# A change to a kernel

A Trainium2 kernel in raw Bass. Each change is traced through the code before it is run; then its result is given, and at the end why.

## The inputs

From the reference program:

~~~python
D_MODEL = 1024
BATCH = 1
SEQ = 256
DEPTH = 2
DEC_BATCH = 8
DEC_SEQ = 4
PAST_LEN = 1024
PAGE_SIZE = 128
N_MIXERS = 2
N_ATTN_LAYERS = (DEPTH + 1) // 2
N_SGU_LAYERS = DEPTH // 2
N_HEADS = 8
QK_NOPE = 128
QK_ROPE = 64
V_HEAD = 128
Q_LORA = 384
KV_LORA = 256
ROPE_THETA = 10000.0
SOFTMAX_SCALE = (QK_NOPE + QK_ROPE) ** -0.5
QUERY_BLOCK = 128
SGU_CHUNK = 128
SGU_HALF = 3 * D_MODEL
SGU_GROUPS = 8
SGU_GROUP_DIM = SGU_HALF // SGU_GROUPS
N_EXPERT_GROUPS = 4
EXPERTS_PER_GROUP = 8
N_EXPERTS = N_EXPERT_GROUPS * EXPERTS_PER_GROUP
TOP_K_EXPERTS = 2
EXPERT_HIDDEN = 256
PLE_DIM = 256
RMS_EPS = 1e-6
LN_EPS = 1e-5
NEG_INF = -1e30
kernel_name = 'hybrid_mla_chunkgmlp_hmoe_step'
~~~

The reference program's inputs, by name, type and shape:

~~~text
x_prompt: float32 [1, 256, 1024]
x_sample: float32 [8, 4, 1024]
cache_ckv: float32 [1, 80, 128, 256]
cache_krope: float32 [1, 80, 128, 64]
page_table: int32 [8, 8]
p_prompt: float32 [2, 1, 256, 256]
p_sample: float32 [2, 8, 4, 256]
g_mix: float32 [2, 1024]
g_ffn: float32 [2, 1024]
g_ple: float32 [2, 1024]
g_final: float32 [1024]
mla_w_in: float32 [1, 1024, 704]
mla_g_q: float32 [1, 384]
mla_g_kv: float32 [1, 256]
mla_w_qb: float32 [1, 384, 1536]
mla_w_uk: float32 [1, 256, 8, 128]
mla_w_uv: float32 [1, 256, 8, 128]
mla_w_o: float32 [1, 1024, 1024]
sgu_w_in: float32 [1, 1024, 6144]
sgu_b_in: float32 [1, 6144]
sgu_g_v: float32 [1, 3072]
sgu_b_v: float32 [1, 3072]
sgu_w_s: float32 [1, 8, 128, 128]
sgu_b_s: float32 [1, 8, 128]
sgu_w_out: float32 [1, 3072, 1024]
moe_w_rg: float32 [2, 1024, 4]
moe_b_rg: float32 [2, 4]
moe_w_re: float32 [2, 1024, 32]
moe_b_re: float32 [2, 32]
moe_w_gate: float32 [2, 32, 1024, 256]
moe_w_up: float32 [2, 32, 1024, 256]
moe_w_down: float32 [2, 32, 256, 1024]
ple_w_proj: float32 [2, 256, 1024]
ple_w_gate: float32 [2, 1024, 1024]
~~~

## The kernel

This version passes the check below. Parts that the changes do not touch are left out, as marked.

~~~python
from contextlib import ExitStack
import numpy as np
import concourse.bass as bass
from concourse import mybir
FP = mybir.dt.float32
I32 = mybir.dt.int32
ACT = mybir.ActivationFunctionType
ALU = mybir.AluOpType
AX = mybir.AxisListType
P = 128
D, KD = 1024, 8
NP_, NS_ = 256, 32
T = NP_ + NS_
TOK = [(0, 128), (128, 128), (256, 32)]
H, DEC_B, DEC_S = 8, 8, 4
QL, KV, RO = 384, 256, 64
PAST, PAGE = 1024, 128
PAGES = PAST // PAGE
SCALE = (128 + 64) ** -0.5
FF, FT = 3072, 24
LAG, OUT_K = 7, 17
# ... lines 22 to 24 left out
PASSES = -(-T // WIN)
COLS = PASSES * PAIRS + 1
# ... lines 27 to 32 stand in the diff
S_GATE = [109, 246]
# ... lines 34 to 53 stand in the diff
    with ExitStack() as ctx:
        program(nc, io, ctx)
def program(nc, io, ctx):
    made = {}
    def sem(name):
        if name not in made:
            made[name] = ctx.enter_context(nc.semaphore(name))
        return made[name]
    def sb(name, shape, dt=FP):
        return ctx.enter_context(nc.sbuf_tensor(name + "_sb", shape, dt))
    ring_t = sb("ring", [P, RING * SLOT])
    h_t = sb("h", [P, KD, T])
    hn_t = sb("hn", [P, KD, T])
    const = sb("const", [P, N_CONST])
    par = sb("par", [P, N_PAR])
    w_r = sb("w_r", [P, 2, KD, G + NE])
    b_r = sb("b_r", [P, 2, G + NE])
    eps = sb("eps", [P, 3])
    std_t = sb("std", [P, T])
    rstd_t = sb("rstd", [P, T])
    ptab = sb("ptab", [1, DEC_B * PAGES], I32)
# ... lines 75 to 78 left out
    ps = ctx.enter_context(nc.psum_tensor("ps", [P, 8, 512], FP))
    ident, ones = const[:, C_ID:C_ID + P], const[:, C_ONE:C_ONE + P]
    class Area:
        def __init__(self):
            self.at = 0
        def take(self, n, parts=P):
            a = scr[0:parts, self.at:self.at + n]
            self.at += n
            assert self.at <= SCR, self.at
            return a
    A = Area()
# ... lines 90 to 96 stand in the diff
    s_p = A.take(2 * 384).rearrange("p (b n) -> p b n", b=2)
    p_p = A.take(2 * 384).rearrange("p (b n) -> p b n", b=2)
    pt_p = A.take(384)
    p_s = A.take(PAST + NS_)
    pt_s = A.take(9 * P).rearrange("p (g r) -> p g r", g=9)
    ola_s = A.take(KV)
    snew = A.take(NS_)
# ... lines 104 to 111 stand in the diff
    nmx = sm[:, 8:12].rearrange("p (u n) -> p u n", u=2)
    lsum = sm[:, 12:16].rearrange("p (u n) -> p u n", u=2)
# ... lines 114 to 125 left out
    M.at = FT * T
# ... lines 127 to 144 left out
    M.at = SCR - 5 * SLOT
# ... lines 146 to 153 left out
    R.at = SCR - 5 * SLOT + 3 * D
# ... lines 155 to 185 left out
    U.at = max(U.at, SCR - 5 * SLOT + 6 * D)
# ... lines 187 to 192 left out
    def bank(b, n=512):
        return ps[:, b, 0:n]
    def ring(s, at, n):
        o = (s % RING) * SLOT + at
        assert o + n <= RING * SLOT
        return ring_t[:, o:o + n]
    owed = [0]
    def owe(n):
        owed[0] += n
    def free_with(ins):
        if owed[0]:
            ins.then_inc(sem("slot_free"), owed[0])
            owed[0] = 0
        return ins
    def wait_slots(pe, s0, s1):
        for s in range(s0, s1):
            pos, n = slot_pos(s)
            pe.wait_ge(sem(f"slot_full{pos}"), 16 * n)
    block = ctx.enter_context(nc.Block())
    @block.sync
    def _(sp):
        stream = io["stream"]
        def load_slot(s):
# ... lines 216 to 242 stand in the diff
                for j in range(RING):
                    sp.wait_ge(sem("slot_free"), i * RING + (j + 1 - RING))
                    sp.dma_start(ring(j, 0, SLOT), stream[bass.ds(i * RING + j, 1)].rearrange("a p n -> (a p) n")
                                 ).then_inc(sem(f"slot_full{j}"), 16)
        load_rounds(2, S_SGU // RING)
        for s in range(S_SGU // RING * RING, S_SGU // RING * RING + RING):
            if s == S_GATE[0]:
                sp.wait_ge(sem("y12_in1"), 32)
                sp.wait_ge(sem("y12_in2"), 32)
# ... lines 252 to 262 left out
    def _(pool):
        def moe(L):
# ... lines 265 to 328 left out
            with pool.If(most > WIN):
# ... lines 330 to 335 left out
                for b in range(2):
                    pool.wait_ge(sem(f"y_put{L}_{b}"), 16 * (PASSES * PAIRS // 2))
                pool.memset(oh_last, 0.0).then_inc(sem(f"staged{L}"), 1)
                pool.wait_ge(sem(f"staged{L}"), 2 * (PASSES - 1) * PAIRS + 1)
            for b in range(2):
                pool.wait_ge(sem(f"x_got{L}_{b}"), 16 * (PAIRS // 2))
                pool.wait_ge(sem(f"y_put{L}_{b}"), 16 * (PAIRS // 2 - b))
            pool.wait_ge(sem("y_none"), 16 * (L + 1))
            for t, (t0, tn) in enumerate(TOK):
                for k in range(2):
                    pool.dma_start(y12[0:tn, k, t, :], y_rows[L][k * T + t0:k * T + t0 + tn, :]
                                   ).then_inc(sem(f"y12_in{t}"), 16)
        pool.wait_ge(sem("ptab_in"), 16)
# ... lines 349 to 361 stand in the diff
        moe(1)
        pool.wait_ge(sem("h_rstd"), 4)
        for k in range(1, KD, 2):
            pool.wait_ge(sem("h_gain"), 8 * H_STAGE["fin"] + k + 1)
# ... lines 366 to 386 stand in the diff
                act.wait_ge(sem("h_sum"), 8 * H_STAGE[name] + k - 1)
            nc.scalar.activation(sq_in[:, k % 2, :], h_t[:, k, :], ACT.Square).then_inc(sem("h_sq"), 1)
        def root_h(name):
# ... lines 390 to 423 stand in the diff
            if h >= 2:
                act.wait_ge(sem("pt_ps"), h - 1)
            nc.scalar.activation(p_p[:, u, 0:128], s_p[:, u, 0:128], ACT.Exp, bias=nmx[:, u, 0:1],
                                 scale=SCALE, accum_out=lsum[:, u, 0:1])
            nc.scalar.activation(p_p[:, u, 128:384], s_p[:, u, 128:384], ACT.Exp, bias=nmx[:, u, 1:2],
                                 scale=SCALE, accum_out=lsum[:, u, 1:2]).then_inc(sem("exp"), 1)
        def copy_pt(h):
            act.wait_ge(sem("pt_ps"), h + 1)
            nc.scalar.activation(pt_p[:, :], bank(2, 384), ACT.Copy).then_inc(sem("pt_sb"), 1)
# ... lines 433 to 438 left out
        def copy_pts(r):
            act.wait_ge(sem("s_pt_ps"), r + 1)
# ... lines 441 to 461 stand in the diff
                    act.wait_ge(sem("hr_ps"), 2 * L + half + 1)
                    nc.scalar.activation(hn_tok[0:tn, t, 512 * half:512 * half + 512], ps[0:tn, 4 + t, :], ACT.Copy
                                         ).then_inc(sem("hr_a"), 1)
            for k in range(KD):
# ... lines 466 to 468 left out
                if k == 0:
                    act.dma_start(pT, io["p"][:, L]).then_inc(sem("pT_in"), 16)
# ... lines 471 to 538 left out
        for t in range(FT):
            act.wait_ge(sem("z_r"), t + 1)
            nc.scalar.activation(vT[:, t % 2, :], vT[:, t % 2, :], ACT.Gelu_apprx_tanh,
                                 bias=par[:, B_IN + FT + t:B_IN + FT + t + 1]).then_inc(sem("z_sb"), 1)
        for t in range(FT):
            if t == 3:
                act.wait_ge(sem("v_mv"), 3)
                nc.scalar.activation(vst[:, 0:2, 0:1], mv[:, 0:2, 1:2], ACT.Sqrt, bias=eps[:, 1:2]).then_inc(sem("v_std"), 1)
                nc.scalar.activation(vst[0:NS_, 2, 0:1], mv[0:NS_, 2, 1:2], ACT.Sqrt, bias=eps[0:NS_, 1:2]).then_inc(sem("v_std"), 1)
            act.wait_ge(sem("z_r"), FT + t + 1)
            nc.scalar.activation(uT[:, t, :], uT[:, t, :], ACT.Gelu_apprx_tanh,
                                 bias=par[:, B_IN + t:B_IN + t + 1]).then_inc(sem("z_sb"), 1)
        act.wait_ge(sem("vs"), 1)
        act.dma_start(io["vs_out"], vsT).then_inc(sem("out"), 16)
        moe(1)
# ... lines 554 to 560 stand in the diff
        def link(ins):
# ... lines 562 to 576 stand in the diff
            if L == 0:
                dve.wait_ge(sem("wr_in"), 32)
                for j in range(2):
                    g0 = G_FFN[j]
                    nc.vector.tensor_tensor(w_r[:, j], w_r[:, j], bc(par[:, g0:g0 + KD].unsqueeze(2), [P, KD, G + NE]), ALU.mult
                                            ).then_inc(sem("scales"), 1)
                nc.vector.tensor_copy(tv[:, :, :, 0:2].rearrange("p k t v -> p t k v"),
                                      const[:, C_TV:C_TV + 12].rearrange("p (t k v) -> p t k v", t=3, k=2)).then_inc(sem("scales"), 1)
            nc.vector.memset(lgs[:, T:3 * P], 0.0).then_inc(sem("scales"), 1)
            nc.vector.memset(sq_sum[:, T:3 * P], 0.0).then_inc(sem("scales"), 1)
# ... lines 587 to 591 left out
        def sum_sq(name, k):
            dve.wait_ge(sem("h_sq"), 8 * H_STAGE[name] + k + 1)
            if k == 0:
                nc.vector.tensor_copy(sq_sum[:, 0:T], sq_in[:, 0, :]).then_inc(sem("h_sum"), 1)
            else:
                nc.vector.tensor_tensor(sq_sum[:, 0:T], sq_sum[:, 0:T], sq_in[:, k % 2, :], ALU.add
                                        ).then_inc(sem("h_sum"), 1)
            dve.wait_ge(sem("h_sum"), 8 * H_STAGE[name] + k + 1)
        def rstd(name):
            dve.wait_ge(sem("h_std"), H_STAGE[name] + 1)
            nc.vector.reciprocal(rstd_t[:, :], std_t[:, :]).then_inc(sem("h_rstd"), 1)
# ... lines 603 to 639 stand in the diff
            nc.vector.tensor_tensor(s_p[:, u, :], bank(u, 384), aconst[:, C_MSK:C_MSK + 384], ALU.add).then_inc(sem("masked"), 1)
            dve.wait_ge(sem("masked"), h + 1)
            link(nc.vector.tensor_reduce(mx[:, 0:1], s_p[:, u, 0:128], AX.X, ALU.max))
            link(nc.vector.tensor_reduce(mx[:, 1:2], s_p[:, u, 128:384], AX.X, ALU.max))
            nc.vector.tensor_scalar(nmx[:, u, :], mx, -SCALE, None, ALU.mult).then_inc(sem("nmax"), 1)
        def norm_prompt(h):
            u = h % 2
            dve.wait_ge(sem("exp"), h + 1)
            link(nc.vector.reciprocal(rl[:, u, :], lsum[:, u, :]))
            link(nc.vector.tensor_scalar(p_p[:, u, 0:128], p_p[:, u, 0:128], rl[:, u, 0:1], None, ALU.mult))
            nc.vector.tensor_scalar(p_p[:, u, 128:384], p_p[:, u, 128:384], rl[:, u, 1:2], None, ALU.mult).then_inc(sem("p_n"), 1)
# ... lines 651 to 653 left out
        def max_sample(r):
            dve.wait_ge(sem("s_ps"), r + 1)
            link(nc.vector.tensor_tensor(snew, ps[:, 6, 0:NS_], aconst[:, C_SMSK + NS_ * r:C_SMSK + NS_ * r + NS_], ALU.add))
            link(nc.vector.tensor_reduce(s_mx[:, 0:1], ps[:, 4:6, :], AX.XY, ALU.max))
            link(nc.vector.tensor_reduce(s_mx[:, 1:2], snew, AX.X, ALU.max))
            link(nc.vector.tensor_tensor(s_mx[:, 0:1], s_mx[:, 0:1], s_mx[:, 1:2], ALU.max))
            nc.vector.tensor_scalar(s_nmx, s_mx[:, 0:1], -SCALE, None, ALU.mult).then_inc(sem("s_nmax"), 1)
        def norm_sample(r):
            dve.wait_ge(sem("s_exp"), r + 1)
            link(nc.vector.tensor_tensor(s_l[:, 0:1], s_l[:, 0:1], s_l[:, 1:2], ALU.add))
            link(nc.vector.reciprocal(s_l[:, 1:2], s_l[:, 0:1]))
            nc.vector.tensor_scalar(p_s, p_s, s_l[:, 1:2], None, ALU.mult).then_inc(sem("s_pn"), 1)
        def take_pts(r):
            dve.wait_ge(sem("s_pt_ps"), r + 1)
            nc.vector.tensor_copy(pt_s[:, 4:8, :].rearrange("p g r -> p (g r)"), bank(5)).then_inc(sem("s_pt"), 1)
            nc.vector.tensor_copy(pt_s[0:NS_, 8, :], ps[0:NS_, 6, 0:P]).then_inc(sem("s_pt"), 1)
        def take_ola(r):
            dve.wait_ge(sem("s_o_ps"), r + 1)
            nc.vector.tensor_copy(ola_s, bank(7, KV)).then_inc(sem("s_ola"), 1)
        def take_ol(r):
            dve.wait_ge(sem("s_ot_ps"), r + 1)
            for c in range(2):
                nc.vector.tensor_copy(
# ... lines 677 to 707 stand in the diff
            add_h(m, bank(m % 4, T))
            dve.wait_ge(sem("h_upd"), m + 1)
# ... lines 710 to 890 left out
        for t, (t0, tn) in enumerate(TOK):
            for c in range(6):
                ins = nc.vector.bn_stats(bst[0:tn, 36 * t + 6 * c:36 * t + 6 * c + 6], v_tok[0:tn, t, 512 * c:512 * c + 512])
# ... lines 894 to 898 left out
        for t, (t0, tn) in enumerate(TOK):
# ... lines 900 to 902 left out
        for t in range(FT):
# ... lines 904 to 909 left out
            for c0, cn, r0 in ((0, P, 0), (P, P, 0), (2 * P, NS_, P)):
                ins = nc.vector.scalar_tensor_tensor(out=tm[:, c0:c0 + cn], in0=rs[:, g, r0:r0 + cn], scalar=bv,
# ... lines 912 to 920 left out
        nc.vector.tensor_tensor(vsT, vsT, bc(par[:, B_V:B_V + FT].unsqueeze(2), [P, FT, NS_]), ALU.add).then_inc(sem("vs"), 1)
        dve.wait_ge(sem("h_part"), 17)
        ffn_scales(1)
        for m in range(KD):
            dve.wait_ge(sem("h_part"), 16 + m + 1)
            add_h(m, bank((m + 1) % 4, T))
            dve.wait_ge(sem("h_upd"), 24 + m + 1)
            gain("ffn1", m, hn_t, G_FFN[1])
# ... lines 929 to 1019 stand in the diff
            for j in range(3):
                last = nc.tensor.transpose(ps[:, 2, j * P:(j + 1) * P], p_p[:, h % 2, j * P:(j + 1) * P], ident)
# ... lines 1022 to 1031 left out
            return qs[0:RO, 2, 4 * r + b, :] if c == 2 else qs[:, c, 4 * r + b, :]
        def s_chunk(r, cc):
            u = cc % 2
# ... lines 1035 to 1044 stand in the diff
                    last = mm(ps[32 * b:32 * b + 32, 4 + cc // 2, (cc % 2) * 256:(cc % 2) * 256 + 256],
                              q_of(r, b, c), mov, start=(c == 0), stop=(c == 2))
            last.then_inc(sem("key_free"), 1)
# ... lines 1048 to 1065 stand in the diff
                    last = mm(ps[32 * b:32 * b + 32, 7, 0:KV], pt_s[:, 2 * cc + g, 32 * b:32 * b + 32],
                              ring(j, (2 * b + g) * KV, KV), start=(cc == 0 and g == 0), stop=False)
            last.then_inc(sem("rows_free"), 1)
            if cc == 3:
                for b in range(4):
                    last = mm(ps[32 * b:32 * b + 32, 7, 0:KV], pt_s[0:NS_, 8, 32 * b:32 * b + 32], ckt[0:NS_, 2, :], start=False, stop=True)
                last.then_inc(sem("s_o_ps"), 1)
        def s_out(r):
            pe.wait_ge(sem("s_ola"), r + 1)
# ... lines 1075 to 1096 stand in the diff
        pe.wait_ge(sem("ol"), H)
        pe.wait_ge(sem("s_ol"), 4)
# ... lines 1099 to 1111 stand in the diff
            last = mm(ps[0:G + NE, 7, 0:T], w_r[:, L, k, :], h_t[:, k, :], start=(k == 0), stop=(k == KD - 1))
            if k == KD - 1:
# ... lines 1114 to 1139 left out
            pe.wait_ge(sem("scales"), 5 + 2 * L)
# ... lines 1141 to 1379 left out
        at = 0
        for m in range(4):
# ... lines 1382 to 1384 left out
            _, at = out_part(m, 0, OUT_K, at)
# ... lines 1386 to 1389 left out
        for m in range(KD):
            if m >= 4:
                pe.wait_ge(sem("h_upd"), 24 + m - 3)
            last, at = out_part(m, OUT_K if m < 4 else 0, FT, at)
# ... lines 1394 to 1398 left out
def _tiles(w, cols):
    k = w.shape[0] // P
    return np.concatenate([w[:, c].reshape(k, P, -1).transpose(1, 0, 2).reshape(P, -1) for c in cols], 1)
def _slots(a):
# ... lines 1403 to 1417 stand in the diff
    for L in range(2):
        parts.append(_slots(_tiles(i["ple_w_proj"][L], cols(D))))
# ... lines 1420 to 1432 left out
def _constants():
    c, ac = np.zeros((P, N_CONST), np.float32), np.zeros((P, N_ACONST), np.float32)
# ... lines 1435 to 1437 left out
    for at in (0, 2 * P):
        ac[:, C_MSK + at:C_MSK + at + P] = np.where(q <= r, 0, NEG)
    rb, rs_, key = r // 32, r % DEC_S, np.arange(NS_)[None, :]
    for rnd in range(2):
# ... lines 1442 to 1445 left out
    c[0:NS_, C_WSM:C_WSM + NS_] = ((r // DEC_S == q // DEC_S) & (r % DEC_S <= q % DEC_S))[0:NS_, 0:NS_]
    pos = np.concatenate([np.arange(NP_), np.tile(PAST + np.arange(DEC_S), DEC_B)]).astype(np.float32)
# ... lines 1448 to 1456 stand in the diff
            c[:, C_TV + 4 * t + 2 * k + 1] = k * T + P * t + np.arange(P) - OOB
    return c, ac
def _params(i):
    col = lambda v: v.reshape(-1, P).T
    return np.concatenate([col(v) for v in (
        i["g_mix"][0], i["g_mix"][1], i["g_ffn"][0], i["g_ffn"][1], i["g_ple"][0], i["g_ple"][1], i["g_final"],
        i["mla_g_q"][0], i["mla_g_kv"][0], i["sgu_b_in"][0], i["sgu_g_v"][0], i["sgu_b_v"][0])], 1)
def kernel(**inputs):
# ... lines 1465 to 1469 left out
    ckv, kr = i["cache_ckv"][0], i["cache_krope"][0]
    n_phys = ckv.shape[0]
# ... lines 1472 to 1477 left out
    arrays = {
# ... lines 1479 to 1490 left out
        "wss": np.tile(w_s[:, :DEC_S, :DEC_S].transpose(2, 0, 1), (DEC_B, 1, DEC_B)),
        "bs": np.broadcast_to(np.concatenate([b_s, np.tile(b_s[:, :DEC_S], (1, DEC_B))], 1), (P, 8, 160)),
# ... lines 1493 to 1495 left out
    io = {k: nc.dram_tensor(k, v.shape, mybir.dt.from_np(v.dtype), kind="ExternalInput").ap() for k, v in arrays.items()}
    outs = {"y_out": (P, KD, T), "ckv_out": (P, 2, T), "kr_out": (RO, T), "vs_out": (P, FT, NS_)}
    for k, shape in outs.items():
        io[k] = nc.dram_tensor(k, shape, FP, kind="ExternalOutput").ap()
    io["hn_rows"] = [nc.dram_tensor(f"hn_rows{L}", (T, D), FP).ap() for L in range(2)]
    io["y_rows"] = [nc.dram_tensor(f"y_rows{L}", (2 * T, D), FP).ap() for L in range(2)]
# ... lines 1502 to 1511 left out
~~~

## The check

Each version is built for the chip and then run in the instruction-level simulator with its race detector on. The run must end, and the outputs must be finite and agree with the reference within bounds. A version can fail by a data race, a semaphore race, a deadlock, NaN or inf, wrong values, a read of memory that it has not written, or a refusal by the build. The simulator fills memory that was never written with NaN and refuses most reads of bytes that still belong to an earlier tile.

## Change 1, to the kernel above

~~~diff
--- before.py
+++ after.py
@@ -27,6 +27,7 @@
 OOB = 9999.0
 NEG = -1e30
 SLOT, RING = 2048, 12
+ROW_POS = [0, 1, 2, 3, 4, 5, 6, 11]
 S_IN, S_QB, S_UK, S_UV, S_O = 0, 3, 6, 7, 8
 S_PROJ = [12, 149]
 S_MOE = [13, 150]
@@ -34,20 +35,20 @@
 S_SGU, S_OUT = 113, 137
 N_SLOTS = 250
 C_ID, C_ONE, C_LT, C_WM, C_WSM, C_IOTA, C_INV, C_TV = 0, 128, 256, 384, 512, 544, 672, 675
-N_CONST = 687
+C_MK = 687
+N_CONST = 689
 C_MSK, C_SMSK, C_COS, C_SIN = 0, 384, 448, 736
 N_ACONST = 1024
 G_MIX, G_FFN, G_PLE, G_FIN, G_Q, G_KV = [0, 8], [16, 24], [32, 40], 48, 56, 59
 B_IN, G_V, B_V = 61, 109, 133
 N_PAR = 157
-NORMS = [("mix0", 8), ("cq", 3), ("ckv", 2)]
-N_IDX = {name: n for n, (name, _) in enumerate(NORMS)}
-N_BASE = {name: sum(k for _, k in NORMS[:n]) for n, (name, _) in enumerate(NORMS)}
-N_K = dict(NORMS)
+Q_SEQ = [("n", 0), ("n", 1), ("n", 2), ("n", 3), ("r", 0), ("n", 4), ("r", 1), ("n", 5), ("r", 2), ("n", 6), ("r", 3), ("n", 7)]
+Q_AT = {tile: n + 1 for n, tile in enumerate(Q_SEQ)}
 NEXT = ["mix1", "fin"]
 H_STAGE = {"ffn0": 0, "ple0": 1, "mix1": 2, "ffn1": 3, "ple1": 4, "fin": 5}
 H_RSTD = {"ple0": 0, "mix1": 1, "ple1": 2, "fin": 3}
 PLE_BANK = (4, 5, 6, 0)
+QL_BANK = (6, 7, 4, 5)
 def slot_pos(s):
     return s % RING, s // RING + 1
 def build(nc, io):
@@ -90,7 +91,8 @@
     aconst = A.take(N_ACONST)
     cq = A.take(3 * T).rearrange("p (k t) -> p k t", k=3)
     ckvT = A.take(2 * T).rearrange("p (k t) -> p k t", k=2)
-    krT = A.take(T, RO)
+    kz = A.take(2 * T).rearrange("p (e t) -> p e t", e=2)
+    krn = A.take(NS_, RO)
     ckt = A.take(3 * KV).rearrange("p (t c) -> p t c", t=3)
     qn = A.take(H * T).rearrange("p (h t) -> p h t", h=H)
     ql = A.take(H * 2 * T).rearrange("p (h c t) -> p h c t", h=H, c=2)
@@ -104,8 +106,10 @@
     keys = A.take(2 * 4 * 2 * 384).rearrange("p (u b g n) -> p u b g n", u=2, b=4, g=2)
     rt = pt_s.rearrange("p g r -> p (g r)")[:, 0:2 * T].rearrange("p (a t) -> p a t", a=2)
     sm = A.take(32)
-    qr = hn_t[0:RO, :, :]
-    sq_a, sq_c = qn[:, 0:3, :], qn[:, 3:5, :]
+    rn = pt_s.rearrange("p g r -> p (g r)")[:, 2 * T:3 * T]
+    qr = hn_t[:, 0:H // 2, :]
+    flat = ql.rearrange("p h c t -> p (h c) t")
+    sq_x, araw, sq_a, sq_c = flat[:, 0:8, :], flat[:, 8:11, :], flat[:, 11:14, :], flat[:, 14:16, :]
     oT = qn
     qs = qn.rearrange("p h t -> p (h t)")[:, 0:3 * DEC_B * 32].rearrange("p (c b n) -> p c b n", c=3, b=DEC_B)
     mx, s_mx, s_nmx, s_l = sm[:, 0:2], sm[:, 2:4], sm[:, 4:5], sm[:, 5:7]
@@ -216,27 +220,31 @@
             pos, _ = slot_pos(s)
             if s >= RING:
                 sp.wait_ge(sem("slot_free"), s - RING + 1)
-            sp.dma_start(ring(pos, 0, SLOT), stream[s]).then_inc(sem(f"slot_full{pos}"), 16)
-        def load_keys(rnd, cc, u):
-            sp.wait_ge(sem("key_free"), cc * 2 + (4 * rnd + u + 1))
+            n = 512 if s == S_QB + 2 else SLOT
+            sp.dma_start(ring(pos, 0, n), stream[s][:, 0:n]).then_inc(sem(f"slot_full{pos}"), 16)
+        def load_keys(chunk):
+            u = chunk % 2
+            if chunk >= 2:
+                sp.wait_ge(sem("key_free"), chunk - 1)
             for b in range(4):
                 for pg in range(2):
-                    at = (4 * rnd + b) * PAGES + 2 * u + pg
-                    page = sp.value_load(ptab[0:1, bass.ds(cc * 4 + at, 1)], min_val=0,
-                                         max_val=io["n_phys"] - 1)
+                    at = (chunk // 4 * 4 + b) * PAGES + 2 * (chunk % 4) + pg
+                    page = sp.value_load(ptab[0:1, at:at + 1], min_val=0, max_val=io["n_phys"] - 1)
                     sp.dma_start(keys[:, u, b, pg, :],
                                  io["key_pages"][bass.ds(page, 1)].rearrange("a p n -> (a p) n")
                                  ).then_inc(sem(f"key_full{u}"), 16)
         sp.dma_start(h_t[:, :, :], io["x"]).then_inc(sem("x_in"), 16)
-        for s in range(RING):
+        for s in range(S_UK + 1):
             load_slot(s)
         sp.wait_ge(sem("ptab_in"), 16)
-        for rnd in range(2):
-            with sp.Fori(0, 2) as cc:
-                for u in range(2):
-                    load_keys(rnd, cc, u)
+        load_keys(0)
+        load_keys(1)
+        for s in range(S_UV, RING - 1):
+            load_slot(s)
+        for chunk in range(2, 8):
+            load_keys(chunk)
         sp.wait_ge(sem("rows_free"), 8)
-        for s in range(RING, 2 * RING):
+        for s in range(RING - 1, 2 * RING):
             load_slot(s)
         def load_rounds(r0, r1):
             with sp.Fori(r0, r1) as i:
@@ -349,13 +357,11 @@
         for c in range(8):
             if c < 7:
                 pool.wait_ge(sem("slot_free"), c + 1)
-            else:
-                pool.wait_ge(sem("rows_free"), 1)
             for b in range(4):
                 for pg in range(2):
                     at = (4 * (c // 4) + b) * PAGES + 2 * (c % 4) + pg
                     page = pool.value_load(ptab[0:1, at:at + 1], min_val=0, max_val=io["n_phys"] - 1)
-                    pool.dma_start(ring(c % 7, (2 * b + pg) * KV, KV),
+                    pool.dma_start(ring(ROW_POS[c], (2 * b + pg) * KV, KV),
                                    io["row_pages"][bass.ds(page, 1)].rearrange("a p n -> (a p) n")
                                    ).then_inc(sem(f"rows_full{c // 4}"), 16)
         moe(0)
@@ -366,21 +372,12 @@
             pool.tensor_tensor(hn_t[:, k, :], hn_t[:, k, :], rstd_t[:, :], ALU.mult).then_inc(sem("y_p"), 1)
     @block.scalar
     def _(act):
-        def square(name, src, sq, k):
-            nc.scalar.activation(sq[:, k, :], src[:, k, :], ACT.Square).then_inc(sem("sq"), 1)
-        def root(name, feats):
-            n = N_IDX[name]
-            act.wait_ge(sem("ss_ps"), n + 1)
-            if n >= 1:
-                act.wait_ge(sem("hn"), N_BASE[name])
+        def square(src, dst):
+            nc.scalar.activation(dst, src, ACT.Square).then_inc(sem("sq"), 1)
+        def root(n, feats):
+            act.wait_ge(sem("ss_ps"), n)
             nc.scalar.activation(std_t[:, :], bank(7, T), ACT.Sqrt, bias=eps[:, 0:1],
                                  scale=1.0 / feats).then_inc(sem("std"), 1)
-        def norm(name, src, sq, feats, k0=0):
-            for k in range(k0, N_K[name]):
-                if k == N_K[name] - 1:
-                    nc.scalar.activation(eps[:, 2:3], eps[:, 0:1], ACT.Sqrt)
-                square(name, src, sq, k)
-            root(name, feats)
         def square_h(name, k):
             act.wait_ge(sem("h_upd"), 8 * H_STAGE[name] + k + 1)
             if k >= 2:
@@ -390,34 +387,38 @@
             act.wait_ge(sem("h_ss"), H_STAGE[name] + 1)
             nc.scalar.activation(std_t[:, :], bank(7, T), ACT.Sqrt, bias=eps[:, 0:1],
                                  scale=1.0 / D).then_inc(sem("h_std"), 1)
-        act.dma_start(par[:, :], io["par"]).then_inc(sem("const_in"), 16)
+        act.dma_start(par[:, :], io["par"]).then_inc(sem("par_in"), 16)
+        act.dma_start(ptab[:, :], io["ptab"]).then_inc(sem("ptab_in"), 16)
         act.dma_start(const[:, :], io["const"]).then_inc(sem("const_in"), 16)
         act.dma_start(aconst, io["aconst"]).then_inc(sem("aconst_in"), 16)
-        act.dma_start(ptab[:, :], io["ptab"]).then_inc(sem("ptab_in"), 16)
+        act.wait_ge(sem("eps"), 2)
+        nc.scalar.activation(eps[:, 2:3], eps[:, 0:1], ACT.Sqrt)
+        act.wait_ge(sem("x_in"), 16)
+        for k in range(KD):
+            square(h_t[:, k, :], sq_x[:, k, :])
+        root(1, D)
+        act.wait_ge(sem("a_sb"), 2)
+        for c in range(2):
+            square(ckvT[:, c, :], sq_c[:, c, :])
+        root(2, KV)
+        for k in range(3):
+            act.wait_ge(sem("a_sb"), 2 * k + 4)
+            square(araw[:, k, :], sq_a[:, k, :])
+        act.wait_ge(sem("ckv_n"), 2)
+        act.dma_start(io["ckv_out"], ckvT[:, :, :]).then_inc(sem("out"), 16)
+        act.wait_ge(sem("kr"), 1)
+        for a in range(2):
+            act.dma_start(io["kr_out"][32 * a:32 * a + 32], kz[64 * a:64 * a + 32, 0, :]).then_inc(sem("out"), 16)
+        root(3, QL)
+        nc.scalar.activation(eps[:, 2:3], eps[:, 0:1], ACT.Exp)
+        act.wait_ge(sem("ckt_ps"), 1)
+        nc.scalar.activation(ckt[:, 0:2, :].rearrange("p t c -> p (t c)"), bank(6), ACT.Copy).then_inc(sem("ckt"), 1)
+        nc.scalar.activation(ckt[0:NS_, 2, :], ps[0:NS_, 7, 0:KV], ACT.Copy).then_inc(sem("ckt"), 1)
         act.dma_start(w_r[:, :, :, :], io["w_r"]).then_inc(sem("wr_in"), 16)
         act.dma_start(b_r[:, :, :], io["b_r"]).then_inc(sem("wr_in"), 16)
-        act.wait_ge(sem("x_in"), 16)
-        act.wait_ge(sem("eps"), 2)
-        norm("mix0", h_t, hn_t, D)
-        for m in range(5):
-            act.wait_ge(sem("a_ps"), m + 1)
-            dst = cq[:, m, :] if m < 3 else ckvT[:, m - 3, :]
-            nc.scalar.activation(dst, bank(m, T), ACT.Copy).then_inc(sem("a_sb"), 1)
-            if m == 2:
-                act.wait_ge(sem("a_sb"), 3)
-                norm("cq", cq, sq_a, QL)
-        act.wait_ge(sem("a_sb"), 5)
-        norm("ckv", ckvT, sq_c, KV)
-        act.wait_ge(sem("hn"), N_BASE["ckv"] + 2)
-        act.dma_start(io["ckv_out"], ckvT[:, :, :]).then_inc(sem("out"), 16)
-        act.wait_ge(sem("kr"), 1)
-        act.dma_start(io["kr_out"], krT).then_inc(sem("out"), 16)
-        for h in range(H):
-            act.wait_ge(sem("qn_ps"), h + 1)
-            nc.scalar.activation(qn[:, h, :], bank(2 + h % 2, T), ACT.Copy).then_inc(sem("qn_sb"), 1)
         for h in range(H):
             act.wait_ge(sem("ql_ps"), 2 * h + 1)
-            nc.scalar.activation(ql[:, h, 0, :], bank((2 * h) % 4, T), ACT.Copy).then_inc(sem("ql_a"), 1)
+            nc.scalar.activation(ql[:, h, 0, :], bank(QL_BANK[2 * h % 4], T), ACT.Copy).then_inc(sem("ql_a"), 1)
         def exp_prompt(h):
             u = h % 2
             act.wait_ge(sem("nmax"), h + 1)
@@ -441,21 +442,21 @@
             nc.scalar.activation(pt_s[:, 0:4, :].rearrange("p g r -> p (g r)"), bank(4), ACT.Copy
                                  ).then_inc(sem("s_pt"), 1)
         exp_prompt(0)
+        exp_prompt(1)
         for h in range(H):
-            if h + 1 < H:
-                exp_prompt(h + 1)
             copy_pt(h)
-            if h == 3:
-                copy_pts(0)
-            if h in (2, 7):
+            if h in (2, 6):
                 exp_sample(h // 4)
-        copy_pts(1)
-        for h in range(0, H, 2):
+            if h + 2 < H:
+                exp_prompt(h + 2)
+            if h in (3, 7):
+                copy_pts(h // 4)
+        for h in range(H):
             act.wait_ge(sem("o_ps"), h + 1)
-            nc.scalar.activation(oT[:, h, :], bank(h % 4, T), ACT.Copy).then_inc(sem("o_a"), 1)
+            nc.scalar.activation(oT[:, h, :], bank(h % 4, T), ACT.Copy).then_inc(sem("o_sb"), 1)
         def moe(L):
             if L == 0:
-                act.wait_ge(sem("out"), 32)
+                act.wait_ge(sem("out"), 48)
             ffn, ple = f"ffn{L}", f"ple{L}"
             def copy_rows(half):
                 for t, (t0, tn) in enumerate(TOK):
@@ -554,7 +555,7 @@
         for k in range(0, KD, 2):
             act.wait_ge(sem("y_d"), k // 2 + 1)
             act.dma_start(io["y_out"][:, k, :], hn_t[:, k, :]).then_inc(sem("out"), 16)
-        act.wait_ge(sem("out"), 16 * (3 + KD))
+        act.wait_ge(sem("out"), 16 * (4 + KD))
     @block.vector
     def _(dve):
         done = [0]
@@ -562,15 +563,6 @@
             done[0] += 1
             ins.then_inc(sem("dve_step"), 1)
             dve.wait_ge(sem("dve_step"), done[0])
-        def norm(name, src, dst, g0):
-            dve.wait_ge(sem("std"), N_IDX[name] + 1)
-            if N_IDX[name]:
-                dve.wait_ge(sem("hn"), N_BASE[name])
-            link(nc.vector.reciprocal(rstd_t[:, :], std_t[:, :]))
-            for k in range(N_K[name]):
-                nc.vector.scalar_tensor_tensor(out=dst[:, k, :], in0=src[:, k, :],
-                                               scalar=par[:, g0 + k:g0 + k + 1], in1=rstd_t[:, :],
-                                               op0=ALU.mult, op1=ALU.mult).then_inc(sem("hn"), 1)
         def bc(a, shape):
             return a.to_broadcast(shape)
         def ffn_scales(L):
@@ -603,37 +595,70 @@
             dve.wait_ge(sem("h_rstd"), H_RSTD[name] + 1)
         nc.vector.memset(eps[:, 0:1], 1e-6).then_inc(sem("eps"), 1)
         nc.vector.memset(eps[:, 1:2], 1e-5).then_inc(sem("eps"), 1)
-        dve.wait_ge(sem("const_in"), 32)
-        norm("mix0", h_t, hn_t, G_MIX[0])
+        dve.wait_ge(sem("par_in"), 16)
+        dve.wait_ge(sem("x_in"), 16)
+        for k in range(KD):
+            nc.vector.tensor_scalar(hn_t[:, k, :], h_t[:, k, :], par[:, G_MIX[0] + k:G_MIX[0] + k + 1], None, ALU.mult
+                                    ).then_inc(sem("hx"), 1)
+        dve.wait_ge(sem("sq"), KD)
+        link(nc.vector.tensor_tensor(sq_x[:, 0:4, :], sq_x[:, 0:4, :], sq_x[:, 4:8, :], ALU.add))
+        link(nc.vector.tensor_tensor(sq_x[:, 0:2, :], sq_x[:, 0:2, :], sq_x[:, 2:4, :], ALU.add))
+        nc.vector.tensor_tensor(sq_x[:, 0, :], sq_x[:, 0, :], sq_x[:, 1, :], ALU.add).then_inc(sem("x_sum"), 1)
+        dve.wait_ge(sem("std"), 1)
+        link(nc.vector.reciprocal(rstd_t[:, :], std_t[:, :]))
+        for c in range(2):
+            dve.wait_ge(sem("a_ps"), c + 1)
+            nc.vector.tensor_tensor(ckvT[:, c, :], bank(c, T), rstd_t[:, :], ALU.mult).then_inc(sem("a_sb"), 1)
+        dve.wait_ge(sem("const_in"), 16)
         dve.wait_ge(sem("aconst_in"), 16)
         cos, sin = aconst[:, C_COS:C_COS + T], aconst[:, C_SIN:C_SIN + T]
-        norm("cq", cq, cq, G_Q)
-        norm("ckv", ckvT, ckvT, G_KV)
-        dve.wait_ge(sem("a_ps"), 7)
-        link(nc.vector.tensor_tensor(rt[0:RO, 0, :], ps[0:RO, 5, 0:T], cos[0:RO], ALU.mult))
-        link(nc.vector.tensor_tensor(rt[0:RO, 1, :], ps[0:RO, 6, 0:T], sin[0:RO], ALU.mult))
-        nc.vector.tensor_tensor(krT, rt[0:RO, 0, :], rt[0:RO, 1, :], ALU.add).then_inc(sem("kr"), 1)
-        dve.wait_ge(sem("kr"), 1)
-        dve.wait_ge(sem("ckt_ps"), 1)
-        nc.vector.tensor_copy(ckt[:, 0:2, :].rearrange("p t c -> p (t c)"), bank(0)).then_inc(sem("ckt"), 1)
-        nc.vector.tensor_copy(ckt[0:NS_, 2, :], ps[0:NS_, 1, 0:KV]).then_inc(sem("ckt"), 1)
-        for p in range(H // 2):
-            b0 = 4 + 2 * (p % 2)
-            dve.wait_ge(sem("qr_ps"), p + 1)
-            link(nc.vector.tensor_tensor(rt[:, 0, :], bank(b0, T), cos, ALU.mult))
-            link(nc.vector.tensor_tensor(rt[:, 1, :], bank(b0 + 1, T), sin, ALU.mult))
-            link(nc.vector.tensor_tensor(qr[:, 2 * p, :], rt[0:RO, 0, :], rt[0:RO, 1, :], ALU.add))
-            nc.vector.tensor_tensor(qr[:, 2 * p + 1, :], rt[RO:P, 0, :], rt[RO:P, 1, :], ALU.add).then_inc(sem("qr"), 1)
-            dve.wait_ge(sem("qr"), p + 1)
-        for h in range(H):
-            dve.wait_ge(sem("ql_ps"), 2 * h + 2)
-            nc.vector.tensor_copy(ql[:, h, 1, :], bank((2 * h + 1) % 4, T)).then_inc(sem("ql_d"), 1)
-        dve.wait_ge(sem("ql_a"), H)
-        dve.wait_ge(sem("ql_d"), H)
-        for c in range(3):
-            a, n = (ql[:, :, c, NP_:T], P) if c < 2 else (qr[:, :, NP_:T], RO)
-            nc.vector.tensor_copy(qs[0:n, c].rearrange("p b (h s) -> p b h s", h=H),
-                                  a.rearrange("p h (b s) -> p b h s", b=DEC_B)).then_inc(sem("qs"), 1)
+        def turn_rope(src):
+            nc.vector.tensor_tensor(rt[:, 0, :], src, cos, ALU.mult)
+            nc.vector.tensor_tensor(rt[0:RO, 1, :], src[RO:P], sin[RO:P], ALU.mult)
+            link(nc.vector.tensor_tensor(rt[RO:P, 1, :], src[0:RO], sin[0:RO], ALU.mult))
+        dve.wait_ge(sem("a_ps"), 3)
+        turn_rope(bank(2, T))
+        link(nc.vector.tensor_tensor(rt[:, 0, :], rt[:, 0, :], rt[:, 1, :], ALU.add))
+        for e in range(2):
+            ins = nc.vector.scalar_tensor_tensor(out=kz[:, e, :], in0=rt[:, 0, :], scalar=const[:, C_MK + e:C_MK + e + 1],
+                                                 in1=rstd_t[:, :], op0=ALU.mult, op1=ALU.mult)
+        link(ins)
+        for a in range(2):
+            ins = nc.vector.tensor_copy(krn[32 * a:32 * a + 32, :], kz[64 * a:64 * a + 32, 0, NP_:T])
+        ins.then_inc(sem("kr"), 1)
+        dve.wait_ge(sem("std"), 2)
+        dve.wait_ge(sem("sq"), KD + 2)
+        link(nc.vector.reciprocal(rn, std_t[:, :]))
+        for c in range(2):
+            nc.vector.scalar_tensor_tensor(out=ckvT[:, c, :], in0=ckvT[:, c, :], scalar=par[:, G_KV + c:G_KV + c + 1],
+                                           in1=rn, op0=ALU.mult, op1=ALU.mult).then_inc(sem("ckv_n"), 1)
+        for k in range(3):
+            dve.wait_ge(sem("a_ps"), 4 + k)
+            nc.vector.scalar_tensor_tensor(out=cq[:, k, :], in0=bank(3 + k, T), scalar=par[:, G_Q + k:G_Q + k + 1],
+                                           in1=rstd_t[:, :], op0=ALU.mult, op1=ALU.mult).then_inc(sem("a_sb"), 1)
+            nc.vector.tensor_tensor(araw[:, k, :], bank(3 + k, T), rstd_t[:, :], ALU.mult).then_inc(sem("a_sb"), 1)
+        dve.wait_ge(sem("std"), 3)
+        link(nc.vector.reciprocal(rstd_t[:, :], std_t[:, :]))
+        def take_q(tile):
+            kind, n = tile
+            dve.wait_ge(sem("q_ps"), Q_AT[tile])
+            if kind == "n":
+                nc.vector.tensor_tensor(qn[:, n, :], bank(n % 4, T), rstd_t[:, :], ALU.mult).then_inc(sem("q_sb"), 1)
+            else:
+                turn_rope(bank(4 + n % 2, T))
+                nc.vector.tensor_tensor(qr[:, n, :], rt[:, 0, :], rt[:, 1, :], ALU.add).then_inc(sem("q_sb"), 1)
+                dve.wait_ge(sem("q_sb"), Q_AT[tile])
+        for tile in Q_SEQ[0:4]:
+            take_q(tile)
+        for a in (cos, sin):
+            ins = nc.vector.tensor_tensor(a, a, rstd_t[:, :], ALU.mult)
+        link(ins)
+        for tile in Q_SEQ[4:]:
+            take_q(tile)
+        def take_ql(h0, h1):
+            for h in range(h0, h1):
+                dve.wait_ge(sem("ql_ps"), 2 * h + 2)
+                nc.vector.tensor_copy(ql[:, h, 1, :], bank(QL_BANK[(2 * h + 1) % 4], T)).then_inc(sem("ql_d"), 1)
         def max_prompt(h):
             u = h % 2
             dve.wait_ge(sem("sc_ps"), h + 1)
@@ -677,31 +702,42 @@
                     ql[:, :, c, NP_ + 16 * r:NP_ + 16 * r + 16].rearrange("p h (b s) -> p b h s", b=4),
                     ps[:, 6, 128 + 128 * c:256 + 128 * c].rearrange("p (b h s) -> p b h s", b=4, h=H)
                 ).then_inc(sem("s_ol"), 1)
+        take_ql(0, 6)
         max_prompt(0)
+        take_ql(6, H)
+        dve.wait_ge(sem("ql_a"), H)
+        dve.wait_ge(sem("ql_d"), H)
+        for c in range(2):
+            nc.vector.tensor_copy(qs[:, c].rearrange("p b (h s) -> p b h s", h=H),
+                                  ql[:, :, c, NP_:T].rearrange("p h (b s) -> p b h s", b=DEC_B)).then_inc(sem("qs"), 1)
+        for e in range(2):
+            for a in range(2):
+                nc.vector.tensor_copy(
+                    qs[32 * a:32 * a + 32, 2].rearrange("p b (h e s) -> p b h e s", h=H // 2, e=2)[:, :, :, e, :],
+                    qr[64 * a + 32 * e:64 * a + 32 * e + 32, :, NP_:T].rearrange("p h (b s) -> p b h s", b=DEC_B)
+                ).then_inc(sem("qs"), 1)
+        norm_prompt(0)
+        max_prompt(1)
         for h in range(H):
-            if h == 6:
-                take_ol(0)
-            if h + 1 < H:
-                max_prompt(h + 1)
-            norm_prompt(h)
             if h == 3:
                 norm_sample(0)
-            if h == 5:
+            if h == 4:
+                take_pts(0)
+            if h + 1 < H:
+                norm_prompt(h + 1)
+            if h in (2, 6):
+                max_sample(h // 4)
+            if h + 2 < H:
+                max_prompt(h + 2)
+            if h == 7:
+                norm_sample(1)
                 take_ola(0)
-            if h == 7:
-                max_sample(1)
             take_prompt(h)
-            if h == 2:
-                max_sample(0)
-            if h == 3:
-                take_pts(0)
-        norm_sample(1)
+        take_ol(0)
         take_pts(1)
         take_ola(1)
         take_ol(1)
-        for h in range(1, H, 2):
-            dve.wait_ge(sem("o_ps"), h + 1)
-            nc.vector.tensor_copy(oT[:, h, :], bank(h % 4, T)).then_inc(sem("o_d"), 1)
+        dve.wait_ge(sem("o_ps"), H)
         ffn_scales(0)
         for m in range(KD):
             dve.wait_ge(sem("h_part"), m + 1)
@@ -929,91 +965,96 @@
             if m >= 1:
                 sum_sq("ffn1", m - 1)
         sum_sq("ffn1", KD - 1)
-        dve.wait_ge(sem("out"), 48)
+        dve.wait_ge(sem("out"), 64)
         moe(1)
         for k in range(0, KD, 2):
             nc.vector.tensor_tensor(hn_t[:, k, :], hn_t[:, k, :], rstd_t[:, :], ALU.mult).then_inc(sem("y_d"), 1)
     @block.tensor
     def _(pe):
         mm = nc.tensor.matmul
-        def sum_sq(name, sq, k):
-            n = N_IDX[name]
-            if n and k == 0:
-                pe.wait_ge(sem("std"), n)
-            pe.wait_ge(sem("sq"), N_BASE[name] + k + 1)
-            last = mm(bank(7, T), ones, sq[:, k, :], start=(k == 0), stop=(k == N_K[name] - 1))
-            if k == N_K[name] - 1:
-                last.then_inc(sem("ss_ps"), 1)
-            else:
-                free_with(last)
-        def norm(name, sq, k0=0):
-            for k in range(k0, N_K[name]):
-                sum_sq(name, sq, k)
         def keep_busy(b, n):
             for _ in range(n):
                 mm(bank(b), ident, const[:, 0:512], start=True, stop=True)
-        pe.sem_inc(sem("key_free"), 2)
-        pe.wait_ge(sem("const_in"), 32)
-        norm("mix0", hn_t)
-        wait_slots(pe, S_IN, S_IN + 3)
-        at = 0
-        for m, mn in enumerate([P] * 5 + [RO] * 2):
+        def a_tile(m):
+            if m % 2 == 0:
+                wait_slots(pe, S_IN + m // 2, S_IN + m // 2 + 1)
             for k in range(KD):
                 if m == 0:
-                    pe.wait_ge(sem("hn"), N_BASE["mix0"] + k + 1)
-                last = mm(ps[0:mn, m, 0:T], ring(S_IN, at, mn), hn_t[:, k, :], start=(k == 0), stop=(k == KD - 1))
-                at += mn
+                    pe.wait_ge(sem("hx"), k + 1)
+                last = mm(bank(m, T), ring(S_IN, m * D + k * P, P), hn_t[:, k, :], start=(k == 0), stop=(k == KD - 1))
+                if k == 0:
+                    free_with(last)
             last.then_inc(sem("a_ps"), 1)
-            if m == 3:
-                norm("cq", sq_a)
-        owe(3)
-        norm("ckv", sq_c)
-        pe.wait_ge(sem("a_sb"), 5)
-        pe.wait_ge(sem("hn"), N_BASE["ckv"] + 2)
+            if m % 2 == 1:
+                owe(1)
+        def squares(sq, n, n_sq):
+            for k in range(n):
+                pe.wait_ge(sem("sq"), n_sq + k + 1)
+                last = mm(bank(7, T), ones, sq[:, k, :], start=(k == 0), stop=(k == n - 1))
+            last.then_inc(sem("ss_ps"), 1)
+        a_tile(0)
+        pe.wait_ge(sem("const_in"), 16)
+        pe.wait_ge(sem("x_sum"), 1)
+        mm(bank(7, T), ones, sq_x[:, 0, :], start=True, stop=True).then_inc(sem("ss_ps"), 1)
+        a_tile(1)
+        a_tile(2)
+        pe.wait_ge(sem("std"), 1)
+        squares(sq_c, 2, KD)
+        for m in range(3, 6):
+            a_tile(m)
+        wait_slots(pe, S_QB, S_QB + 3)
+        def q_tile(tile):
+            kind, n = tile
+            if kind == "n":
+                b, j = n % 4, n
+                if n >= 4:
+                    pe.wait_ge(sem("q_sb"), Q_AT["n", n - 4])
+            else:
+                b, j = 4 + n % 2, H + n
+                if n >= 2:
+                    pe.wait_ge(sem("q_sb"), Q_AT["r", n - 2])
+            if tile == Q_SEQ[0]:
+                pe.wait_ge(sem("a_sb"), 2 + 2 * 3)
+            if tile == Q_SEQ[2]:
+                pe.wait_ge(sem("kr"), 1)
+            for k in range(3):
+                last = mm(bank(b, T), ring(S_QB, j * 384 + k * P, P), cq[:, k, :], start=(k == 0), stop=(k == 2))
+                if k == 0:
+                    free_with(last)
+            last.then_inc(sem("q_ps"), 1)
+        q_tile(Q_SEQ[0])
+        q_tile(Q_SEQ[1])
+        pe.wait_ge(sem("std"), 2)
+        squares(sq_a, 3, KD + 2)
+        q_tile(Q_SEQ[2])
+        q_tile(Q_SEQ[3])
+        pe.wait_ge(sem("ckv_n"), 2)
+        pe.wait_ge(sem("std"), 3)
         for t, (t0, tn) in enumerate(TOK):
             for c in range(2):
-                last = nc.tensor.transpose(ps[0:tn, t // 2, (t % 2) * KV + c * P:(t % 2) * KV + c * P + P],
+                last = nc.tensor.transpose(ps[0:tn, 6 + t // 2, (t % 2) * KV + c * P:(t % 2) * KV + c * P + P],
                                            ckvT[:, c, t0:t0 + tn], ident)
         last.then_inc(sem("ckt_ps"), 1)
-        wait_slots(pe, S_QB, S_QB + 3)
-        def q_tile(j, b):
-            for k in range(3):
-                last = mm(bank(b, T), ring(S_QB, j * 384 + k * P, P), cq[:, k, :], start=(k == 0), stop=(k == 2))
-            return last
-        for h in range(H):
-            if h >= 2:
-                pe.wait_ge(sem("qn_sb"), h - 1)
-            q_tile(h, 2 + h % 2).then_inc(sem("qn_ps"), 1)
-        pe.wait_ge(sem("kr"), 1)
-        pe.wait_ge(sem("std"), N_IDX["ckv"] + 1)
-        for p in range(H // 2):
-            if p >= 2:
-                pe.wait_ge(sem("qr"), p - 1)
-            q_tile(H + 2 * p, 4 + 2 * (p % 2))
-            q_tile(H + 2 * p + 1, 5 + 2 * (p % 2)).then_inc(sem("qr_ps"), 1)
+        for tile in Q_SEQ[4:]:
+            q_tile(tile)
         owe(3)
-        wait_slots(pe, S_UK, S_UK + 1)
-        pe.wait_ge(sem("ckt"), 2)
-        for h in range(H):
-            pe.wait_ge(sem("qn_sb"), h + 1)
-            for c in range(2):
-                if h >= 2:
-                    pe.wait_ge(sem("ql_a" if c == 0 else "ql_d"), h - 1)
-                mm(bank((2 * h + c) % 4, T), ring(S_UK, h * KV + c * P, P), qn[:, h, :], start=True, stop=True).then_inc(sem("ql_ps"), 1)
-            if h == 0:
-                pe.wait_ge(sem("qn_sb"), H)
-        owe(1)
-        pe.wait_ge(sem("ql_a"), H)
-        pe.wait_ge(sem("ql_d"), H)
-        pe.wait_ge(sem("qr"), H // 2)
+        def ql_tiles(h0, h1):
+            for h in range(h0, h1):
+                for c in range(2):
+                    if h >= 2:
+                        pe.wait_ge(sem("ql_a" if c == 0 else "ql_d"), h - 1)
+                    last = mm(bank(QL_BANK[(2 * h + c) % 4], T), ring(S_UK, h * KV + c * P, P), qn[:, h, :], start=True, stop=True)
+                    last.then_inc(sem("ql_ps"), 1)
         def scores(h):
             u = h % 2
             if h >= 2:
                 pe.wait_ge(sem("masked"), h - 1)
+            pe.wait_ge(sem("ql_a"), h + 1)
+            pe.wait_ge(sem("ql_d"), h + 1)
             for c0, q0, kn in ((0, 0, P), (P, P, NP_)):
                 free_with(mm(ps[:, u, c0:c0 + kn], ql[:, h, 0, q0:q0 + P], ckvT[:, 0, 0:kn], start=True, stop=False))
                 mm(ps[:, u, c0:c0 + kn], ql[:, h, 1, q0:q0 + P], ckvT[:, 1, 0:kn], start=False, stop=False)
-                last = mm(ps[:, u, c0:c0 + kn], qr[:, h, q0:q0 + P], krT[:, 0:kn], start=False, stop=True)
+                last = mm(ps[:, u, c0:c0 + kn], qr[:, h // 2, q0:q0 + P], kz[:, h % 2, 0:kn], start=False, stop=True)
             last.then_inc(sem("sc_ps"), 1)
         def turn_p(h):
             pe.wait_ge(sem("p_n"), h + 1)
@@ -1035,10 +1076,8 @@
             pe.wait_ge(sem(f"key_full{u}"), 128 * (2 * r + cc // 2 + 1))
             if cc == 0 and r == 1:
                 pe.wait_ge(sem("s_pt"), 3)
-            if cc == 3 and r == 1:
-                pe.wait_ge(sem("s_ol"), 2)
             if cc == 0 and r == 0:
-                pe.wait_ge(sem("qs"), 3)
+                pe.wait_ge(sem("qs"), 6)
             for c in range(3):
                 for b in range(4):
                     mov = keys[:, u, b, :, c * P:(c + 1) * P] if c < 2 else keys[0:RO, u, b, :, 256:384]
@@ -1048,18 +1087,22 @@
             if cc == 3:
                 for c in range(3):
                     for b in range(4):
-                        mov = ckvT[:, c, NP_:T] if c < 2 else krT[:, NP_:T]
+                        mov = ckvT[:, c, NP_:T] if c < 2 else krn
                         last = mm(ps[32 * b:32 * b + 32, 6, 0:NS_], q_of(r, b, c), mov, start=(c == 0), stop=(c == 2))
                 last.then_inc(sem("s_ps"), 1)
         def s_turn(r):
             pe.wait_ge(sem("s_pn"), r + 1)
             for g in range(8):
                 nc.tensor.transpose(ps[:, 4 + g // 4, (g % 4) * P:(g % 4) * P + P], p_s[:, g * P:(g + 1) * P], ident)
+            if r == 1:
+                pe.wait_ge(sem("s_ol"), 2)
             nc.tensor.transpose(ps[0:NS_, 6, 0:P], p_s[:, PAST:PAST + NS_], ident).then_inc(sem("s_pt_ps"), 1)
         def v_chunk(r, cc):
-            j = (4 * r + cc) % 7
+            j = ROW_POS[4 * r + cc]
             if cc == 0:
                 pe.wait_ge(sem("s_pt"), 3 * r + 3)
+                if r == 1:
+                    pe.wait_ge(sem("s_ola"), 1)
                 pe.wait_ge(sem(f"rows_full{r}"), 32 * 16)
             for g in range(2):
                 for b in range(4):
@@ -1075,22 +1118,32 @@
             for c in range(2):
                 last = nc.tensor.transpose(ps[:, 6, P + c * P:2 * P + c * P], ola_s[:, c * P:(c + 1) * P], ident)
             last.then_inc(sem("s_ot_ps"), 1)
-        def head(h):
+        def head(h, between=()):
             turn_p(h)
             if h + 2 < H:
-                if h == 5:
-                    s_out(0)
                 scores(h + 2)
+            for cc in between:
+                v_chunk(0, cc)
             apply_p(h)
-        scores(0), scores(1)
-        s_chunk(0, 0), s_chunk(0, 1), head(0), head(1)
-        s_chunk(0, 2), head(2)
-        s_chunk(0, 3), head(3), s_turn(0)
-        s_chunk(1, 0), v_chunk(0, 0), v_chunk(0, 1), head(4)
-        s_chunk(1, 1), v_chunk(0, 2), v_chunk(0, 3), head(5)
-        s_chunk(1, 2), head(6)
-        s_chunk(1, 3), head(7)
-        s_turn(1)
+        wait_slots(pe, S_UK, S_UK + 1)
+        pe.wait_ge(sem("ckt"), 2)
+        pe.wait_ge(sem("q_sb"), len(Q_SEQ))
+        ql_tiles(0, 4)
+        scores(0)
+        ql_tiles(4, 6)
+        scores(1)
+        ql_tiles(6, H)
+        owe(1)
+        s_chunk(0, 0), s_chunk(0, 1)
+        head(0), s_chunk(0, 2)
+        head(1), s_chunk(0, 3)
+        head(2)
+        head(3), s_turn(0)
+        head(4), s_chunk(1, 0), s_chunk(1, 1)
+        head(5), s_chunk(1, 2), s_chunk(1, 3)
+        head(6, (0, 1))
+        head(7, (2, 3))
+        s_out(0), s_turn(1)
         for cc in range(4):
             v_chunk(1, cc)
         s_out(1)
@@ -1099,13 +1152,12 @@
         wait_slots(pe, S_UV, S_UV + 1)
         for h in range(H):
             if h >= 4:
-                pe.wait_ge(sem("o_a" if h % 2 == 0 else "o_d"), (h - 4) // 2 + 1)
+                pe.wait_ge(sem("o_sb"), h - 3)
             for c in range(2):
                 last = mm(bank(h % 4, T), ring(S_UV, c * D + h * P, P), ql[:, h, c, :], start=(c == 0), stop=(c == 1))
             last.then_inc(sem("o_ps"), 1)
         owe(1)
-        pe.wait_ge(sem("o_a"), H // 2)
-        pe.wait_ge(sem("o_d"), H // 2)
+        pe.wait_ge(sem("o_sb"), H)
         def route_part(L, k):
             pe.wait_ge(sem("scales"), 2)
             pe.wait_ge(sem("h_upd"), 8 * H_STAGE[f"ffn{L}"] + k + 1)
@@ -1403,15 +1455,15 @@
     return a.reshape(P, -1, SLOT).transpose(1, 0, 2)
 def _stream(i):
     cols = lambda n: [slice(c, c + P) for c in range(0, n, P)]
-    swap = lambda c0: [*range(c0 + 32, c0 + 64), *range(c0, c0 + 32)]
     w_in, w_qb = i["mla_w_in"][0], i["mla_w_qb"][0]
     a = QL + KV
-    parts = [_slots(_tiles(w_in, cols(a) + [slice(a, a + RO), swap(a)]))]
+    r1, r2 = [*range(a, a + 32)], [*range(a + 32, a + RO)]
+    parts = [_slots(_tiles(w_in, [slice(c, c + P) for c in range(QL, a, P)] + [r1 + r1 + r2 + r2] + cols(QL)))]
     q = [slice(192 * h, 192 * h + 128) for h in range(H)]
     for p in range(H // 2):
-        r = [192 * (2 * p + j) + 128 for j in range(2)]
-        q += [[*range(r[0], r[0] + RO), *range(r[1], r[1] + RO)], swap(r[0]) + swap(r[1])]
-    parts.append(_slots(_tiles(w_qb, q)))
+        q.append([192 * (2 * p + e) + 128 + 32 * half + f for half in range(2) for e in range(2) for f in range(32)])
+    w = _tiles(w_qb, q)
+    parts.append(_slots(np.concatenate([w, np.zeros((P, 3 * SLOT - w.shape[1]), np.float32)], 1)))
     parts.append(_slots(i["mla_w_uk"][0].transpose(2, 1, 0).reshape(P, -1)))
     parts.append(_slots(i["mla_w_uv"][0].reshape(2, P, -1).transpose(1, 0, 2).reshape(P, -1)))
     parts.append(_slots(_tiles(i["mla_w_o"][0], cols(D))))
@@ -1448,9 +1500,11 @@
     inv = (1.0 / (np.float32(10000.0) ** (np.arange(0, RO, 2, dtype=np.float32) / np.float32(RO)))).astype(np.float32)
     ang = (pos[None, :] * inv[np.arange(P) % 32][:, None]).astype(np.float32)
     ac[:, C_COS:C_COS + T] = np.cos(ang)
-    ac[:, C_SIN:C_SIN + T] = np.sin(ang) * np.where(np.arange(P) % 64 < 32, -1, 1)[:, None]
+    ac[:, C_SIN:C_SIN + T] = np.sin(ang) * np.where(np.arange(P) < 64, 1, -1)[:, None]
     c[:, C_IOTA:C_IOTA + P] = np.arange(P)
     c[NS_:, C_INV + 2] = 1e6
+    for e in range(2):
+        c[:, C_MK + e] = np.arange(P) % 64 // 32 == e
     for t in range(3):
         for k in range(2):
             c[:, C_TV + 4 * t + 2 * k] = P * t + np.arange(P) - OOB
~~~

### Trace

1. The diff in order.
- Constants: `ROW_POS`, `C_MK`, `N_CONST` 687 to 689, `Q_SEQ`/`Q_AT`, `QL_BANK`.
- Scratch: `kz` and `krn` replace `krT`; `rn` in `pt_s`; `qr` in half of `hn_t`; squares in `ql`.
- Sync: short slot 5, unrolled key chunks, slot 11 loaded late.
- Pool: row chunk 7 goes to slot 11 without its wait.
- ACT: three roots, split DMAs, new exp/copy order, `o_sb`, `out` counts.
- DVE: scaling after the projection, new rope, `q_sb`, six `qs` increments, new attention order.
- PE: `a_tile`, `q_tile`, `ql_tiles`, new head order and bank 6/7 waits.
- Host: column orders, sine sign, masks.

2. Host layout. w_in is 6 tiles of 8*128 = 6144 words, three slots, read at `m*D + k*P`. Tiles 0-1 are ckv, 2 rope, 3-5 cq, as DVE takes them. w_qb is 12*384 = 4608 words: two full slots plus 512, so `n = 512` loads exactly what is read. `C_TV` ends at 675+12 = 687, where `C_MK` starts.

3. Rope algebra. Rows are r1,r1,r2,r2. The top half gets x1 cos + src[64:]*sin[64:] with sine sign -1; the bottom gets x2 cos + x1 sin. Is an operand pair illegal? In `src[RO:P], sin[RO:P]` one input is PSUM and the SBUF one starts at the same partition, so the two-SBUF-input quadrant hazard in the Trainium skill's "VectorE: DVE Perf Modes" does not arise. Mask e keeps rows 32e and 64+32e, matching q's (half, e, f) order, so `qr[:, h // 2]` against `kz[:, h % 2]` selects head h. The `qs` copies map 64a+32e to 32a; 2 + 4 = 6 increments meet `qs` 6.

4. First phase counts. `sq` reaches 8 (x), 10 (ckv), 13 (cq); PE waits 9, 10, then 11..13. `a_sb` is 2 after ckv, then pairs to 8; ACT waits 4, 6, 8 for `araw`. DVE rescales `ckvT` in place: could ACT still be squaring it? `dve.wait_ge(sem("sq"), KD + 2)` closes that. `std_t`: root 2 depends on `a_sb` 2, after the linked reciprocal; root 3 follows `ckv_n` 2, after the linked `rn`. Squares use flat chunks 0-7, 8-10, 11-13, 14-15, disjoint, and `ql` is written only after `ql_ps`, behind all those PE reads.

5. PSUM, first phase. a tiles fill banks 0-5. `q_tile` 0 waits `a_sb` 8, covering banks 0, 1, 3, 4, 5. Bank 2 holds rope: `Q_SEQ[2]` waits `kr`. Bank 7 rewrites wait `std` 1 and 2, and the transposes into 6 and 7 wait `std` 3. `("n",4)` waits `Q_AT["n",0]` = 1; `("r",2)` waits the count of `("r",0)` = 5. The ql tiles start after `ckt` 2 and `q_sb` 12, so banks 4-7 are drained. QL_BANK index 2h%4 gives 6, 4 to ACT; (2h+1)%4 gives 7, 5 to DVE, matching PE.

6. Normalisation. cq carries rstd and gain; `rstd_t` is replaced after `std` 3. The n tiles are multiplied by it; cos and sin are scaled after tiles 0-3 and before `("r",0)`, with the key rope already done. `qr` overwrites `hn_t` after `q_ps`, behind the a-tile reads. `qs` overwrites `qn` after `ql_a` and `ql_d` 8, so every ql matmul has read it.

7. Ring. Three `owe(1)` and one `owe(3)` give `slot_free` 6 at scores(0), and the `owe(1)` after `ql_tiles(6, H)` makes it 7 at scores(2). Row chunk 7 has no wait: who owns slot 11? Sync loads 0-6 and then 7-10; slot 11 comes only after `rows_free` 8. Its first writer is therefore the pool, and all v chunks are done before sync overwrites it. `slot_full11` still counts one stream load. Chunks 0-6 wait `slot_free` c+1.

8. Keys. Chunk 2 waits `key_free` 1, chunk 7 waits 6; PE increments once per `s_chunk`. Each chunk gives 8*16 = 128 on its parity's semaphore and PE asks 128*(2r + cc//2 + 1). The removed `sem_inc` of 2 corresponds to chunks 0 and 1 now starting without a wait.

9. Is there a cycle in the attention order? Start: scores(0) needs ql head 0 and stands behind the ql tiles of heads 0-3 on PE; DVE takes six heads around it, while PE heads 4-5 need only earlier drains. Middle: DVE h=2 `max_sample(0)` needs s_chunk(0,3), after head(1); ACT exp_sample(0) follows copy_pt(2); DVE h=3 norm_sample(0); PE s_turn(0) after head(3); DVE h=4 take_pts(0), ACT copy_pts(0) at h=3. ACT exp_prompt(5) needs nmax 6, given at DVE h=3. All move forward. Last: max_sample(1) at h=6 needs s_chunk(1,3) after head(5); exp_sample(1) is after copy_pt(6); at h=7 take_ola(0) needs v_chunk(0,3), issued in head(7) before apply_p(7), whose turn_p needs p_n 8 from h=6.

10. Buffers there. p_p[u] is rewritten only after `pt_ps` h-1; `nmx[u]` and `lsum[u]` are reused after norm_prompt of the earlier head. `p_s` round 1 follows copy_pts(0), which waited for s_turn(0). `pt_s` round 1 waits `s_pt_ps` 2, after v_chunk(0,3).

11. Bank 6 is the sharp place: `cc == 3 and r == 1` lost its `s_ol` wait. Can s_out(0) write while DVE reads the round-1 scores? s_out(0) now comes later and waits `s_ola` 1, and take_ola(0) follows max_sample(1) on DVE. s_turn(1) writes bank 6 after `s_ol` 2, from take_ol(0). Bank 7: v_chunk(1,0) waits `s_ola` 1. s_out(1) comes after `s_pt` 6. By the Trainium skill's "PSUM — Partial Sum Buffer", two engines in one bank and quadrant collide even at other columns; these waits separate whole banks.

12. Output. o tiles: h >= 4 waits `o_sb` h-3, and the projection waits 8. `dve.wait_ge(sem("o_ps"), H)` keeps DVE's order before `ffn_scales(0)`. `out` has 1 + 2 DMAs = 48, with vs 64, final 16*(4+KD).

13. Space. Scratch grows 576+32-288 = 320 words to about 21344; SCR stands in lines left out, so the assert cannot be evaluated. `oT` now ends at word 6144, below the M offset FT*T = 6912. Other users of `const_in` in omitted lines are not shown.

14. Weighing. No fault emerged. The riskiest new accesses are row chunk 7 in slot 11, closed by `sp.wait_ge(sem("rows_free"), 8)` ahead of the load of slot 11, and bank 6, closed by `s_ola` 1 and `s_ol` 2. What remains is the unseen scratch limit. The forecast is a pass.

Verdict before the run: it passes the check (chance of passing: 80 in 100).

### Result

The version passed the check. It also gave the right result on a Trainium2 chip.

## Why change 1 passed

A near version failed with a data race:

~~~text
RaceCondition: Single-core race (core 0)
WRITE(scr_sb) without proper synchronization with prior op WRITE(scr_sb) which is DVE instruction #164, but this WRITE is only synchronized with DVE instructions through #162.
Prior Instruction I-4171 : DVE TensorCopy out=[dt.float32@scr_sb_set+6704:[[21400, 128], [4, 4], [576, 8], [1, 4]]] in=[dt.float32@ps_set+3328:[[4096, 128], [1, 128]]]  update:S[s_ol]++1
Current Instruction I-4177 : DVE Memset out=[dt.float32@scr_sb_set+7200:[[21400, 128], [1, 96]]] mode=Const constant=0  update:S[scales]++1
~~~

From that version to this one:

~~~diff
--- before.py
+++ after.py
@@ -738,4 +738,5 @@
         take_ola(1)
         take_ol(1)
+        dve.wait_ge(sem("o_ps"), H)
         ffn_scales(0)
         for m in range(KD):
~~~

The near version broke at the hand-over of scratch to `ffn_scales(0)`. Summing the printed `A.take` calls puts `ql` at words 6144 to 10751, while `M.at = FT * T` is 6912, so the next phase reuses `ql`.

The near version's message names the pair. The prior copy carries `s_ol` and starts at 6704 = 6144 + 288 + 256 + 16, the `c` = 1 copy of `take_ol(1)`. Its `[576, 8]` step puts head 1 at 7280 to 7295. The memset carries `scales` and covers 7200 to 7295, so 16 words overlap. Both are DVE instructions, and the message shows the memset synchronized only through #162.

The added `dve.wait_ge(sem("o_ps"), H)` closes this. PE runs `pe.wait_ge(sem("s_ol"), 4)` before the products that increment `o_ps`, and they read `ql`; count 8 therefore covers both the copies and those reads. Before the change, the DVE loop over odd heads waited `o_ps` up to 8. The change moved all `oT` copies to ACT, so the bare wait now does that loop's ordering.

The deciding rule comes from the message: queue order on DVE does not count as synchronization. The VectorE skill page measures stale same-engine reads after writes, not this write after write. The near version on a chip: not run.

The trace in hindsight. The forecast was right. Step 12 decided it by quoting `dve.wait_ge(sem("o_ps"), H)`, but gave only "keeps DVE's order" and did not name the overlapping words or the `s_ol` link through PE. Step 13 compared "word 6144" with 6912 for `oT` alone and did not carry the comparison to `ql`, which spans both. Step 14 ranked slot 11 and bank 6 as riskiest instead.

The scratch doubt in step 13 closes: the printed takes sum to 21344 words and the near version's message shows rows of 21400, leaving 56. The doubt about omitted `const_in` users is settled for the check by the pass. The bank 6 and slot 11 reasons stand on printed waits.

To carry over. When copies move to another engine, list the waits that the removed loop held, and check that the old engine still waits for its own earlier writes before it reuses overlapping scratch.
